# A change to a kernel

A Trainium2 kernel in raw Bass. Each change is traced through the code before it is run; then its result is given, and at the end why.

## The inputs

From the reference program:

~~~python
D_MODEL = 1024
BATCH = 1
SEQ = 1024
DEPTH = 1
ATT_HEADS = 8
ATT_KV_HEADS = 2
ATT_HEAD_DIM = 64
ATT_WIDTH = ATT_HEADS * ATT_HEAD_DIM
WINDOW = 128
ATT_BLOCK = 128
N_BUCKETS = 32
MAX_DISTANCE = 128
ML_HEADS = 4
ML_DQK = 64
ML_DV = 128
ML_WIDTH = ML_HEADS * ML_DV
ML_CHUNK = 64
CONV_K = 4
D_MIX = ATT_WIDTH + ML_WIDTH
IN_SPLITS = [ATT_WIDTH, ATT_KV_HEADS * ATT_HEAD_DIM, ATT_KV_HEADS * ATT_HEAD_DIM,
             ML_HEADS * ML_DQK, ML_HEADS * ML_DQK, ML_WIDTH, ML_WIDTH, ML_HEADS, ML_HEADS]
N_IN = sum(IN_SPLITS)
SPLIT_POINTS = [int(v) for v in np.cumsum(IN_SPLITS)[:-1]]
N_GROUPS = 4
EXPERTS_PER_GROUP = 4
N_EXPERTS = N_GROUPS * EXPERTS_PER_GROUP
TOP_K = 2
D_FF_EXPERT = 512
EPS = 1e-6
kernel_name = "hymba_swa_mlstm_hier_moe"
_drawn_inputs = setup_inputs
def setup_inputs(seed: int = 0) -> dict:
    key = jax.random.key(seed)
    ks = jax.random.split(key, 20)
    f32 = jnp.float32
    nrm = lambda k, shape, s: jax.random.normal(k, shape, f32) * s
    gate_b = jnp.concatenate([
        nrm(ks[9], (DEPTH, ML_HEADS), 0.1),
        jnp.linspace(3.0, 6.0, ML_HEADS, dtype=f32)[None, :] + nrm(ks[10], (DEPTH, ML_HEADS), 0.1)], axis=-1)
    return {
        "x": nrm(ks[0], (BATCH, SEQ, D_MODEL), 1.0),
        "rel_bias": nrm(ks[1], (N_BUCKETS, ATT_HEADS), 0.5),
        "norm_mix_g": 1.0 + nrm(ks[2], (DEPTH, D_MODEL), 0.02),
        "w_in": nrm(ks[3], (DEPTH, D_MODEL, N_IN), D_MODEL ** -0.5),
        "q_norm_g": 1.0 + nrm(ks[4], (DEPTH, ATT_HEAD_DIM), 0.02),
        "k_norm_g": 1.0 + nrm(ks[5], (DEPTH, ATT_HEAD_DIM), 0.02),
        "attn_sink": nrm(ks[6], (DEPTH, ATT_HEADS), 0.5),
        "conv_w": nrm(ks[7], (DEPTH, CONV_K, 2 * ML_HEADS * ML_DQK), CONV_K ** -0.5),
        "conv_b": nrm(ks[8], (DEPTH, 2 * ML_HEADS * ML_DQK), 0.02),
        "gate_b": gate_b,
        "mlstm_norm_g": 1.0 + nrm(ks[11], (DEPTH, ML_WIDTH), 0.02),
        "w_out": nrm(ks[12], (DEPTH, D_MIX, D_MODEL), D_MIX ** -0.5),
        "norm_ffn_g": 1.0 + nrm(ks[13], (DEPTH, D_MODEL), 0.02),
        "w_router_group": nrm(ks[14], (DEPTH, D_MODEL, N_GROUPS), D_MODEL ** -0.5),
        "b_router_group": nrm(ks[15], (DEPTH, N_GROUPS), 0.01),
        "w_router_expert": nrm(ks[16], (DEPTH, D_MODEL, N_EXPERTS), D_MODEL ** -0.5),
        "b_router_expert": nrm(ks[17], (DEPTH, N_EXPERTS), 0.01),
        "w_gate": nrm(ks[18], (DEPTH, N_EXPERTS, D_MODEL, D_FF_EXPERT), D_MODEL ** -0.5),
        "w_up": nrm(jax.random.fold_in(ks[18], 1), (DEPTH, N_EXPERTS, D_MODEL, D_FF_EXPERT), D_MODEL ** -0.5),
        "w_down": nrm(ks[19], (DEPTH, N_EXPERTS, D_FF_EXPERT, D_MODEL), D_FF_EXPERT ** -0.5),
    }
def setup_inputs(seed=0):
    import zlib
    import numpy as np
    out = dict(_drawn_inputs(seed))
    spreads = {}
    factors = {'q_norm_g': 6.43,
     'k_norm_g': 6.996,
     'attn_sink': 64.0,
     'conv_b': 2.866,
     'mlstm_norm_g': 10.103,
     'b_router_group': 62.3,
     'b_router_expert': 14.593,
     'norm_ffn_g': 3.235}
    for name, (base, spread) in spreads.items():
        noise = np.random.default_rng([zlib.crc32(name.encode()), seed]).standard_normal(out[name].shape)
        drawn = base * np.exp(spread * noise) if base else spread * noise
        out[name] = __import__('jax').numpy.asarray(drawn.astype(out[name].dtype))
    for name, factor in factors.items():
        out[name] = (out[name] * factor).astype(out[name].dtype)
    return out
~~~

## The kernel

This version passes the check below. Parts that the changes do not touch are left out, as marked.

~~~python
import concourse.bass as bass
from concourse import mybir
from contextlib import ExitStack
def hymba_layer_program(nc, x, rel_bias, norm_mix_g, w_in, q_norm_g, k_norm_g, attn_sink, conv_w, conv_b,
                        gate_b, mlstm_norm_g, w_out, norm_ffn_g, w_router_group, b_router_group,
                        w_router_expert, b_router_expert, w_gate, w_up, w_down, bucket_onehot, out):
    F32 = mybir.dt.float32
    I32 = mybir.dt.int32
    U32 = mybir.dt.uint32
    F32R = mybir.dt.float32r
    ALU = mybir.AluOpType
    ACT = mybir.ActivationFunctionType
    AX = mybir.AxisListType.X
    P = 128
    S, D = x.shape[1], x.shape[2]
    TILES = S // P
    KC = D // P
    HEADS, HD = attn_sink.shape[1], q_norm_g.shape[1]
    KVH = 2
    G = HEADS // KVH
    AW = HEADS * HD
    KVW = KVH * HD
    MH = gate_b.shape[1] // 2
    CH = conv_w.shape[2]
    TAPS = conv_w.shape[1]
    CC = CH // P
    DQK = CH // 2 // MH
    MW = mlstm_norm_g.shape[1]
    DV = MW // MH
    VE = DV + 1
    PAIRS = MH // 2
    NG = w_router_group.shape[2]
    NE = w_router_expert.shape[2]
    EPG = NE // NG
    FF = w_gate.shape[3]
    FC = FF // P
    HALF = D // 2
    EPS = 1e-6
    NEG = -1.0e30
    NBK = rel_bias.shape[0]
    RLEN = 3 * P
    MAXT = 2 * S // P + NE
    TCOLS = NE * S // P + 2
    OUTR = S + P
    x2 = x.rearrange("b s d -> (b s) d")
    ctx = ExitStack()
    with ctx:
        def sb(name, shape, dt=F32):
# ... lines 49 to 51 left out
        def sems(names):
            return [ctx.enter_context(nc.semaphore(n)) for n in names.split()]
        bias_rows = nc.dram_tensor("bias_rows", (HEADS, RLEN), F32, kind="Internal").ap()
        mix_rows = nc.dram_tensor("mix_rows", (S, D), F32, kind="Internal").ap()
        ffn_in = nc.dram_tensor("ffn_in", (OUTR, D), F32, kind="Internal").ap()
        table = nc.dram_tensor("table", (P * TCOLS, 2), F32, kind="Internal").ap()
        table_v = table.rearrange("(p a) c -> p a c", p=P)
        KVG = 2 * KVW + 2 * MH
        NIN = w_in.shape[2]
        NRES = KVG + CH
        PIECES, PW = 3 * FC, 2 * FF
# ... lines 63 to 70 left out
        wi = wres[:, :].rearrange("p (k n) -> p k n", k=KC)
# ... lines 72 to 93 left out
        gmix = sb("gmix", [P, D])
        gffn = gmix
        gq = sb("gq", [P, HD])
        gk = sb("gk", [P, HD])
        sink = sb("sink", [P, HEADS])
        cw = sb("cw", [P, TAPS, CC])
        cb = sb("cb", [P, CC])
        gb = sb("gb", [64, 1])
        gml = sb("gml", [P, MW // P])
        bias = sb("bias", [P, HEADS, 2 * P])
        rbt = sb("rbt", [NBK, HEADS + P])
        rbias = sb("rbias", [P, NG + NE])
        mhalf = sb("mhalf", [P, 16])
        eps_d, eps_hd, eps_dv = (sb(f"eps_{n}", [P, 16]) for n in ("d", "hd", "dv"))
        tick = sb("tick", [1, 32])
        ones_s = sb("ones_s", [MH, P])
        warm = sb("warm", [1, 2])
        xin = bias[:, :, :].rearrange("p h k -> p (h k)").rearrange("p (u d) -> p u d", u=2)
        ssx = sb("ssx", [P, 1])
        rsx = sb("rsx", [P, 1])
        hn = sb("hn", [P, D])
# ... lines 115 to 119 left out
        lg = sb("lg", [P, G, 2 * P])
        pr = lg
        PT = sb("PT", [P, G, 2, P])
        junk = PT[:, :, :, :].rearrange("p a b c -> p (a b c)")
# ... lines 124 to 154 left out
        brow = osg[0:HEADS, 0:RLEN]
# ... lines 156 to 163 left out
        rows = sb("rows", [P, TCOLS, 2])
# ... lines 165 to 169 left out
        slot_out = [*pieces_of(wres, 6), gmix[:, :], wres[:, 0:PW]]
        EARLY = TILES - 3
        ints = sb("ints", [P, TCOLS + TILES], I32)
        route_e = sb("route_e", [P, TILES * (NG + 1)])
        iota_f, iota_m = sb("iota_f", [P, TCOLS]), sb("iota_m", [P, NG])
# ... lines 175 to 179 left out
        slot_1h = [hn[:, i * P:(i + 1) * P] for i in range(6)]
        col_1h = [*(lg[:, :, :].rearrange("p a b -> p (a b)")[:, i * 2 * TCOLS:(i + 1) * 2 * TCOLS] for i in range(3)),
                  *(cin[:, :, :].rearrange("p a b -> p (a b)")[:, i * 2 * TCOLS:(i + 1) * 2 * TCOLS] for i in range(2)),
                  q_sb[:, 0:2 * TCOLS]]
        T0, T1, J0, J1, S0, S1, O0, X0 = [pb(f"bank_{n}") for n in "t0 t1 j0 j1 s0 s1 o0 x0".split()]
        TB = [T0, T1]
        (ld_xn, ld_x0, ld_x1, ld_gn, ld_gf, ld_mix, st_mix, ld_w0, ld_w2, ld_wr, ld_c, ld_rb, ld_bias, st_brow, st_h, st_h2,
         st_tab, st_zero) = sems("ld_xnorm ld_x0 ld_x1 ld_gain ld_gain_ffn ld_mix st_mix ld_wkvg ld_wconv ld_wrouter ld_consts ld_relbias "
                                 "ld_bias st_brow st_h st_ffn st_table st_zero")
        LDX = [ld_x0, ld_x1]
        (pool_const, pe_brow, dve_brow, pe_bias, dve_bias) = sems("pool_const pe_brow dve_brow pe_bias dve_bias")
        (pe_qkT, pe_hnT, pe_s0, pe_s1, pe_kvg, pe_g, pe_pT0, pe_pT1, pe_q, pe_pv0, pe_o, pe_cin, pe_st,
         pe_vm, pe_h, pe_u, pe_om, pe_mixT, pe_y0, pe_y1, pe_h2T, pe_r) = sems(
            "pe_qkT pe_hnT pe_s0 pe_s1 pe_kvg pe_g pe_pT0 pe_pT1 pe_q pe_pv0 pe_o pe_cin pe_st "
            "pe_vm pe_h pe_u pe_om pe_mixT pe_y0 pe_y1 pe_h2T pe_r")
        (act_v, act_qT, act_ssx, act_ln, act_hnT, act_p0, act_g, act_kvg, act_pT0, act_D, act_p1, act_q,
         act_pT1, act_cin, act_vm, act_mixT, act_qk, act_om, act_ssh, act_h2T, act_ssn) = sems(
            "act_v act_qT act_ssx act_ln act_hnT act_p0 act_g act_kvg act_pT0 act_D act_p1 act_q "
            "act_pT1 act_cin act_vm act_mixT act_qk act_om act_ssh act_h2T act_ssn")
        (dve_kg, dve_az, dve_hn, dve_nm0, dve_L0, dve_L1, dve_nm1, dve_ca, dve_hnT, dve_gT, dve_darg, dve_qg,
         dve_pT0, dve_pT1, dve_kw, dve_att, dve_sd, dve_qkn, dve_C, dve_mix, dve_mixT, dve_h,
         dve_h0, dve_hn2, dve_h2T, dve_rl, dve_cy, dve_sqk, dve_hss) = sems(
            "dve_kg dve_az dve_hn dve_nm0 dve_L0 dve_L1 dve_nm1 dve_ca dve_hnT dve_gT dve_darg dve_qg "
            "dve_pT0 dve_pT1 dve_kw dve_att dve_sd dve_qkn dve_C dve_mix dve_mixT dve_h "
            "dve_h0 dve_hn2 dve_h2T dve_rl dve_cy dve_sqk dve_hss")
        (pool_wr, pe_rp, act_rp) = sems("pool_router_pad pe_router_parts act_router_parts")
        (pool_rx, pool_rqk, pool_rhm, pool_rh, dve_const, dve_den) = sems("pool_rx pool_rqk pool_rhm pool_rh dve_const dve_den")
        (dve_chain, act_chain, pool_chain) = sems("dve_chain act_chain pool_chain")
        (dve_M, pe_pos, dve_pay, st_rows, dve_tab, dve_exps, act_exps) = sems(
            "dve_masks pe_positions dve_payload st_rows dve_tables dve_exponents act_exponentials")
        (dve_onehot, pe_late, dve_rows, dve_cols) = sems("dve_onehots pe_late_slots dve_rows dve_columns")
        (hi0, lo0, act_hnh, dve_hnl) = sems("hi_proj lo_proj act_hn_high dve_hn_low")
        ld_piece = sems(" ".join(f"ld_piece{j}" for j in range(PIECES)))
        (ld_rows, ld_g, st_y, act_hi, lo_ready_w, pe_mx, pe_gup, pe_hT, pe_dnp, act_silu, act_mx, act_hT, act_y,
         dve_mh, dve_mx, dve_hT, dve_y, pool_rowg, dve_wt) = sems(
# ... lines 215 to 222 left out
        def wait(eng, sem, value):
            if not (isinstance(value, int) and value <= 0):
                eng.wait_ge(sem, value)
# ... lines 226 to 237 left out
        def tiles(eng, body, chain=None, per_tile=0):
# ... lines 239 to 256 left out
        def tiles2(eng, body, chain=None, per_tile=0):
# ... lines 258 to 271 left out
        def lo_ready(e, i):
            return (lo_ready_w, e * PIECES + (i + 1))
# ... lines 274 to 276 left out
        def _(sp):
            w_v = w_in[0].rearrange("(k p) n -> p k n", p=P)
            a0 = AW + 2 * KVW
            def load_in(i):
# ... lines 281 to 327 stand in the diff
            def rows_of(dram, t):
                return dram[t * P:t * P + P, :] if isinstance(t, int) else dram[bass.ds(t * P, P), :]
            def load_out(i):
                sp.dma_start(slot_out[i], w_out[0, i * P:(i + 1) * P, :]).then_inc(ld_piece[i], 16)
            def load_mix(t):
                sp.wait_ge(st_mix, 16 * t + 16)
                if not (isinstance(t, int) and t == 0):
                    sp.wait_ge(pe_mixT, t)
                sp.dma_start(hn[:, :], rows_of(mix_rows, t)).then_inc(ld_mix, 16)
            def body(t, u, main, nxt, ahead):
                if main and not nxt:
                    sp.wait_ge(pe_hnT, TILES)
                    load_mix(0)
                    sp.wait_ge(pe_cin, TILES)
                    sp.wait_ge(dve_hn, TILES)
                    for i in range(OUTP):
                        if i == OUTP - 1:
                            sp.wait_ge(lo0, PIECES + 1)
                        load_out(i)
                if main and ahead:
                    sp.wait_ge(pe_hnT, t + 2)
                    sp.dma_start(hn[:, :], rows_of(x2, t + 2)).then_inc(ld_xn, 16)
                if main:
                    sp.wait_ge(dve_mix, t + 1)
                    sp.dma_start(rows_of(mix_rows, t), mix[:, :]).then_inc(st_mix, 16)
            tiles(sp, body)
            sp.wait_ge(dve_L1, TILES)
            sp.dma_start(xin[:, 0, :], x2[0:P, :]).then_inc(LDX[0], 16)
            sp.wait_ge(lo0, PIECES + OUTP)
            sp.dma_start(gffn[:, :], norm_ffn_g[0, :].partition_broadcast(P)).then_inc(ld_gf, 16)
# ... lines 358 to 360 left out
            def load_piece(e, i):
                ei = slice(e, e + 1) if isinstance(e, int) else bass.ds(e, 1)
                dst = slot[i]
                if i < 2 * FC:
                    j, w = i // 2, (wg, wu)[i % 2]
                    dst, src = dst.rearrange("p (k n) -> p k n", k=2), w[ei, :, 2 * j:2 * j + 2, :].rearrange(
                        "e p k n -> (e p) k n")
                else:
                    src = wd[ei, :, i - 2 * FC, :].rearrange("e p n -> (e p) n")
                sp.dma_start(dst, src).then_inc(ld_piece[i], 16)
            def store_ffn_in(t):
                sp.wait_ge(dve_hn2, t + 1)
                sp.dma_start(rows_of(ffn_in, t), h2[:, :]).then_inc(st_h2, 16)
            def body2(t, u, first, last):
# ... lines 375 to 378 left out
                if not last:
                    if not first:
                        sp.wait_ge(st_h, 16 * t)
                        sp.wait_ge(dve_hn2, t)
                        sp.wait_ge(act_ssh, t)
                    sp.dma_start(xin[:, 1 - u, :], rows_of(x2, t + 1)).then_inc(LDX[1 - u], 16)
# ... lines 385 to 388 left out
                sp.dma_start(rows_of(out, t), xin[:, u, :]).then_inc(st_h, 16)
# ... lines 390 to 395 left out
            sp.wait_ge(st_h, 16 * TILES)
# ... lines 397 to 399 left out
            sp.wait_ge(st_h2, 16 * TILES)
            load_piece(0, 11)
            sp.wait_ge(st_rows, 16 * 2 * EARLY)
            sp.dma_start(rows[:, :, :], table_v).then_inc(ld_rows, 16)
            sp.wait_ge(pe_mx, 1)
            with sp.Fori(1, NE) as e:
                for i in range(PIECES):
                    sp.wait_ge(*lo_ready(e - 1, i))
                    load_piece(e, i)
# ... lines 409 to 414 stand in the diff
            chain(pool.memset(flip, 0.0))
            chain(pool.affine_select(out=flip, in_=flip, compare_op=ALU.not_equal, fill=1.0,
                                     base=1 - P, pattern=[[1, P]], channel_multiplier=1))
# ... lines 418 to 424 stand in the diff
                                         base=-q * WRC, pattern=[[-1, NG + NE]], channel_multiplier=1))
            pool.memset(wr[:, :, NG + NE:], 0.0).then_inc(pool_wr, 1)
            chain(pool.memset(selh[:, :, :], 0.0))
            chain(pool.affine_select(out=selh[:, :, :], in_=selh[:, :, :], compare_op=ALU.not_equal, fill=1.0,
                                     base=0, pattern=[[-1, MH], [0, P]], channel_multiplier=1))
            chain(pool.memset(selp[:, :, :], 0.0))
# ... lines 431 to 437 stand in the diff
            chain(pool.tensor_copy(rows[:, :, 0], rows[:, :, 1].bitcast(I32)))
            pool.memset(rows[:, :, 1], 0.0).then_inc(pool_const, 1)
# ... lines 440 to 446 stand in the diff
                chain(pool.memset(z, 0.0))
            chain(pool.memset(pbias[:, :], NEG))
            pool.memset(vm[:, :, DV:VE], 1.0).then_inc(pool_const, 1)
            def pwait(sem, value):
                pool.wait_ge(sem, value)
                if not isinstance(value, int):
# ... lines 453 to 461 stand in the diff
                for t in range(EARLY):
                    for c in range(2):
                        pool.indirect_dma_start(
                            out=table, out_offset=bass.IndirectOffsetOnAxis(
                                ap=desti[:, t, c:c + 1].bitcast(U32), axis=0),
                            in_=pay[:, t, c, :], in_offset=None).then_inc(st_rows, 16)
            def body(t, u, main, nxt, ahead):
                if nxt:
                    pool.wait_ge(dve_sqk, t + 2)
                    rsqrt(rqk[:, :], ssqk[:, :], pool_rqk, eps_hd)
# ... lines 472 to 478 stand in the diff
            def body2(t, u, first, last):
                pool.wait_ge(act_ssh, t + 1)
                rsqrt(rsh[:, :], ssh[:, :], pool_rh, eps_d)
# ... lines 482 to 484 left out
            def gather():
                pool.indirect_dma_start(
                    out=xg[:, :], out_offset=None, in_=ffn_in,
                    in_offset=bass.IndirectOffsetOnAxis(ap=row_g[:, 0:1].bitcast(U32), axis=0)).then_inc(ld_g, 16)
            def scatter_add():
                pool.indirect_dma_start(
                    out=out, out_offset=bass.IndirectOffsetOnAxis(ap=row_s[:, 0:1].bitcast(U32), axis=0),
# ... lines 492 to 496 left out
            pool.wait_ge(st_h2, 16 * TILES)
# ... lines 498 to 502 left out
            pool.wait_ge(st_h, 16 * TILES)
# ... lines 504 to 531 left out
        def _(act):
# ... lines 533 to 539 left out
            def in_high(i):
                act.wait_ge(ld_piece[i], 16)
                cp(whi[:, i * PW:(i + 1) * PW], slot_in[i]).then_inc(hi0, 1)
            def out_high(i):
                act.wait_ge(ld_piece[i], 32)
                act.wait_ge(pe_om, TILES)
                act.activation(whi[:, i * PW:(i + 1) * PW], slot_out[i], ACT.Copy,
                               scale=gml[:, i - AW // P:i - AW // P + 1] if i >= AW // P else 1.0).then_inc(hi0, 1)
# ... lines 548 to 551 left out
            def route_exp(count, n):
                act.wait_ge(dve_exps, n)
                act.activation(route_e[:, 0:count * (NG + 1)], route_e[:, 0:count * (NG + 1)],
                               ACT.Exp).then_inc(act_exps, 1)
            def exps(t, r, nm_done, done):
                act.wait_ge(nm_done, t + 1)
                for j in range(G):
                    h = round_head(r, j)
# ... lines 560 to 573 stand in the diff
                    cp(qT[:, :, :].rearrange("p a b -> p (a b)"), S0[:, :]).then_inc(act_qT, 1)
                    if nxt:
# ... lines 576 to 584 left out
                    act.activation(gfz[32:32 + MH, 1, :], gfz[32:32 + MH, 1, :], ACT.Ln, bias=1.0).then_inc(act_ln, 1)
# ... lines 586 to 588 left out
                if nxt:
                    act.wait_ge(pe_kvg, t + 2)
                    wait(act, dve_qkn, t + 1)
                    if main:
                        act.wait_ge(act_v, t + 1)
# ... lines 594 to 600 stand in the diff
                    act.activation(gbm[:, 3, :], gbm[:, 2, :], ACT.Exp, bias=mprev[:, :])
                    act.activation(GT[32:32 + MH, :], GT[0:MH, :], ACT.Exp, bias=gbm[:, 2, P - 1:P])
# ... lines 603 to 606 left out
                            out_high(i)
                if nxt:
# ... lines 609 to 614 stand in the diff
                    act.wait_ge(dve_darg, t + 1)
                    act.wait_ge(dve_gT, t + 1)
                    for h in range(MH):
                        ins = act.activation(dmat[:, h, :], darg[:, h, :], ACT.Exp, bias=gT[:, h:h + 1])
# ... lines 619 to 621 left out
                    cp(PT[:, 0:2, :, :].rearrange("p a b c -> p (a b c)"), T0[:, :]).then_inc(act_pT1, 1)
                if nxt:
# ... lines 624 to 629 stand in the diff
                    for h in range(MH):
                        c = h // 2
                        ins = act.activation(junk[:, h * DV:(h + 1) * DV], (S0, S1)[h % 2][:, c * VE:c * VE + DV],
                                             ACT.Square, accum_out=hsn[:, h:h + 1])
                    ins.then_inc(act_ssn, 1)
                if nxt:
# ... lines 636 to 651 stand in the diff
                    wait(act, pe_st, t + 1)
                    for c in range(CC):
                        ins = act.activation(qk[:, c, :], cy[:, c, :], ACT.Silu, bias=cb[:, c:c + 1])
# ... lines 655 to 663 left out
            def router_parts(t):
                act.wait_ge(pe_rp, t + 1)
                cp(rpart[:, :], X0[:, 0:P]).then_inc(act_rp, 1)
            def body2(t, u, first, last):
# ... lines 668 to 676 left out
                act.activation(junk, xin[:, u, :], ACT.Square, accum_out=ssh[:, :]).then_inc(act_ssh, 1)
# ... lines 678 to 692 left out
            def hidden_hi(t, half):
                act.wait_ge(pe_hT, 2 * t + half + 1)
                wait(act, pe_dnp, FC * t)
                cp(mhh[:, 2 * half:2 * half + 2, :].rearrange("p a b -> p (a b)"),
                   (S0, X0)[half][:, 0:HF]).then_inc(act_hT, 1)
# ... lines 698 to 752 left out
        def _(pe):
            def transposes(src, dst):
                for b in range(2):
                    for i in range(4):
                        ins = pe.transpose(TB[b][:, i * P:(i + 1) * P], src[:, (4 * b + i) * P:(4 * b + i + 1) * P],
                                           ident[:, :])
                ins.then_inc(dst, 1)
# ... lines 760 to 763 left out
            def project(bank, group, done, main):
                w_h, w_l = (w[:, group * FC * PW:(group + 1) * FC * PW].rearrange("p (k n) -> p k n", k=KC)
                            for w in (whi, wlo))
                for k in range(KC):
                    if not main and k % 2 == 0:
# ... lines 769 to 777 stand in the diff
                transposes(hn, pe_mixT)
            def project_out(t, u, half):
                b, done, read = ((J0, pe_y0, dve_h0), (J1, pe_y1, dve_h))[half]
                if half == 0:
                    pe.wait_ge(dve_mixT, 2 * t + 2)
                if isinstance(t, int) and t == 0:
                    pe.wait_ge(lo0, PIECES + OUTP)
# ... lines 785 to 790 left out
                ins.then_inc(done, 1)
# ... lines 792 to 798 left out
            def body(t, u, main, nxt, ahead):
                v = 1 - u
                if nxt:
                    pe.wait_ge(dve_hn, t + 2)
# ... lines 803 to 814 left out
                def scores(r, done):
# ... lines 816 to 821 left out
                    ins.then_inc(done, 1)
                def probs_T(done):
# ... lines 824 to 827 left out
                    ins.then_inc(done, 1)
                def values(r, done):
# ... lines 830 to 834 left out
                    if done is not None:
                        ins.then_inc(done, 1)
                def conv_channels(cs):
                    for c in cs:
                        for k in range(KC):
                            ins = pe.matmul(J0[:, c * P:(c + 1) * P], wi[:, k, KVG + c * P:KVG + (c + 1) * P],
                                            hnT[:, k, :], start=(k == 0), stop=(k == KC - 1))
                    return ins
                if nxt:
# ... lines 844 to 846 left out
                    if not main:
                        pe.wait_ge(ld_w0, 32)
# ... lines 849 to 854 stand in the diff
                    scores(0, pe_s0)
                if nxt:
# ... lines 857 to 859 left out
                if main:
                    pe.wait_ge(act_qk, t + 1)
                    wait(pe, dve_C, t)
                    for c in range(PAIRS):
                        pe.transpose(X0[:, P + c * P:P + (c + 1) * P], qk[:, PAIRS + c, :], ident[:, :])
# ... lines 865 to 879 left out
                if nxt:
                    wait(pe, ld_w2, 16)
# ... lines 882 to 932 left out
                if not main and nxt:
                    pe.wait_ge(dve_brow, 1)
                    pe.wait_ge(ld_bias, 16)
# ... lines 936 to 991 left out
            pe.wait_ge(ld_wr, 32)
# ... lines 993 to 1047 left out
            def expert(e):
                first = pe.value_load(tabi[0:1, bass.ds(e + FIRST, 1)], min_val=0, max_val=MAXT - 1)
                last = pe.value_load(tabi[0:1, bass.ds(e + LAST, 1)], min_val=0, max_val=MAXT - 1)
# ... lines 1051 to 1053 left out
            with pe.Fori(0, NE) as e:
                expert(e)
# ... lines 1056 to 1064 stand in the diff
                def __init__(self, bufs):
                    self.bufs, self.i, self.at = bufs, 0, 0
                def __call__(self, n):
                    while self.at + n > self.bufs[self.i].shape[1]:
# ... lines 1069 to 1088 left out
            class Route:
# ... lines 1090 to 1118 left out
                def masks(self):
                    T_ = self.T
                    oh2, m2 = self.first_max(self.e2, EPG)
                    dve.tensor_tensor(route_e[:, T_ * NG:T_ * (NG + 1)], m2, self.m1, ALU.subtract).then_inc(dve_exps, 1)
# ... lines 1123 to 1158 left out
                def payload(self):
                    chain(dve.tensor_scalar(self.dst, self.dst, float(TCOLS), None, ALU.mult))
                    chain(dve.scalar_tensor_tensor(self.dst, self.col, -float(P * TCOLS - 1), self.dst, ALU.mult, ALU.add))
                    dve.tensor_copy(desti[:, self.a:self.b, :], self.dst).then_inc(dve_pay, 1)
# ... lines 1163 to 1187 left out
            def in_low(i):
                dve.wait_ge(hi0, i + 1)
                at = slice(i * PW, (i + 1) * PW)
                dve.tensor_tensor(wlo[:, at], slot_in[i], whi[:, at].bitcast(F32), ALU.subtract).then_inc(lo0, 1)
            def out_low(i):
                dve.wait_ge(hi0, PIECES + i + 1)
                at = slice(i * PW, (i + 1) * PW)
                g = gml[:, i - AW // P:i - AW // P + 1] if i >= AW // P else 1.0
                dve.scalar_tensor_tensor(wlo[:, at], slot_out[i], g, whi[:, at].bitcast(F32), ALU.mult,
                                         ALU.subtract).then_inc(lo0, 1)
            def logits(t, r, s_done, l_done, nm_done):
                amx_r, anm_r, aes_r, sink_r = (round_heads(a, r) for a in (amx, anm, aes, sink))
                dve.wait_ge(s_done, t + 1)
                for b, S_ in enumerate((S0, S1)):
                    sv = S_[:, :].rearrange("p (j w k) -> p j w k", j=2, w=2)
                    lv = lg[:, 2 * b:2 * b + 2, :].rearrange("p j (w k) -> p j w k", w=2)
                    bv = bias[:, b * G + r * RH:b * G + r * RH + RH, :].rearrange("p j (w k) -> p j w k", w=2)
# ... lines 1205 to 1208 left out
                dve.wait_ge(l_done, t + 1)
                chain(dve.tensor_reduce(amx_r, lg[:, :, :].rearrange("p (g j) k -> p g j k", g=KVH), AX, ALU.max))
# ... lines 1211 to 1218 stand in the diff
                    dve.tensor_copy(hnT[:, 4:8, :].rearrange("p a b -> p (a b)"), T1[:, :]).then_inc(dve_hnT, 1)
# ... lines 1220 to 1231 stand in the diff
                    dve.tensor_copy(kTw[:, u, :], S1[:, 0:P])
                    dve.tensor_scalar(giz[:, :], S1[0:MH, P:2 * P], gb[0:MH, :], None, ALU.add)
                    ins = dve.tensor_scalar(gfz[32:32 + MH, 2, :], S1[32:32 + MH, P:2 * P], gb[32:32 + MH, :], None,
# ... lines 1235 to 1264 left out
                    dve.tensor_copy(gT[:, :], X0[:, 0:68]).then_inc(dve_gT, 1)
# ... lines 1266 to 1299 left out
                if main:
# ... lines 1301 to 1313 left out
                    wait(dve, st_mix, 16 * t)
# ... lines 1315 to 1328 left out
                    dve.wait_ge(act_ssn, t + 1)
                    dve.tensor_tensor(hss[:, :], hsn[:, :], hd2[:, :], ALU.mult).then_inc(dve_hss, 1)
                    dve.wait_ge(pe_u, t + 1)
                    for c in range(PAIRS):
                        ins = dve.scalar_tensor_tensor(Cst[:, c, :], Cst[:, c, :], dec[:, c:c + 1],
                                                       X0[:, c * VE:(c + 1) * VE], ALU.mult, ALU.add)
# ... lines 1335 to 1338 left out
                    for h in range(MH):
                        c = h // 2
                        ins = dve.scalar_tensor_tensor(
# ... lines 1342 to 1347 stand in the diff
                    if not main:
                        dve.wait_ge(st_zero, 64)
                    for c in range(CC):
                        ins = dve.tensor_scalar(cy[:, c, :], cin[:, c, 0:P], cw[:, 0, c:c + 1], None, ALU.mult)
                    chain(ins)
                    for k in range(1, TAPS):
                        for c in range(CC):
                            ins = dve.scalar_tensor_tensor(cy[:, c, :], cin[:, c, k:k + P], cw[:, k, c:c + 1],
                                                           cy[:, c, :], ALU.mult, ALU.add)
# ... lines 1357 to 1372 stand in the diff
                dve.tensor_copy(h2T[:, 4:8, :].rearrange("p a b -> p (a b)"), S1[:, :]).then_inc(dve_h2T, 1)
            def router_logits(t):
                dve.wait_ge(pe_r, t + 1)
                ti = slice(t, t + 1) if isinstance(t, int) else bass.ds(t, 1)
                dve.tensor_tensor(rl[:, ti, :].rearrange("p t n -> p (t n)"), X0[:, 2 * P:2 * P + NG + NE], rbias[:, :],
                                  ALU.add).then_inc(dve_rl, 1)
            early, late = Route(0, EARLY, 1), Route(EARLY, TILES, 2)
            def body2(t, u, first, last):
# ... lines 1381 to 1403 left out
                wait(dve, st_h2, 16 * t)
# ... lines 1405 to 1410 left out
            def split_lo(e, i):
                dve.wait_ge(act_hi, e * PIECES + (i + 1))
# ... lines 1413 to 1415 left out
            dve.wait_ge(ld_gf, 16)
            chain(dve.tensor_scalar(gffn[:, :], gffn[:, :], float(D) ** 0.5, None, ALU.mult))
            dve.wait_ge(st_mix, 16 * TILES)
# ... lines 1419 to 1433 left out
            dve.tensor_copy(row_g[:, :], rows[:, 0, 0:1]).then_inc(dve_rows, 1)
# ... lines 1435 to 1561 left out
~~~

## The check

Each version is built for the chip and then run in the instruction-level simulator with its race detector on. The run must end, and the outputs must be finite and agree with the reference within bounds. A version can fail by a data race, a semaphore race, a deadlock, NaN or inf, wrong values, a read of memory that it has not written, or a refusal by the build. The simulator fills memory that was never written with NaN and refuses most reads of bytes that still belong to an earlier tile. The race detector takes semaphore waits and drains, with what follows from them, as order. Queue order serves between TensorE's matmuls and transposes, except in the row-tile case below; on another engine it does not order a compute instruction's write after an earlier compute instruction's read, whatever the distance. It also counts as data races, when nothing orders them, two engines on one PSUM bank and 32-partition quadrant, reads included; two matmuls from different row tiles of one tiling mode into one bank and quadrant; and two Pool instructions in which different Q7 cores both read or both write the same 16 partitions, the cores being counted from each operand's start partition. A wait on an engine's compute instruction covers its earlier compute instructions. Most reads of SBUF or PSUM bytes last written under another tensor's name are refused, padding included.

## Change 1, to the kernel above

~~~diff
--- before.py
+++ after.py
@@ -281,47 +281,52 @@
                 c0, j = (0, a0 + CH, a0 + CH + MW)[i // FC], i % FC
                 sp.dma_start(slot_in[i].rearrange("p (k n) -> p k n", k=2),
                              w_v[:, 2 * j:2 * j + 2, c0:c0 + FF]).then_inc(ld_piece[i], 16)
+            def load_small(pairs):
+                for src, dst in pairs:
+                    with nc.allow_non_contiguous_dma("small constants"):
+                        sp.dma_start(dst, src).then_inc(ld_c, 16)
             sp.dma_start(hn[:, :], x2[0:P, :]).then_inc(ld_xn, 16)
             sp.dma_start(gmix[:, :], norm_mix_g[0, :].partition_broadcast(P)).then_inc(ld_gn, 16)
-            sp.dma_start(rbt[:, 0:HEADS], rel_bias).then_inc(ld_rb, 16)
-            sp.dma_start(rbt[:, HEADS:], bucket_onehot).then_inc(ld_rb, 16)
             sp.dma_start(wi[:, :, 0:2 * KVW], w_v[:, :, AW:a0]).then_inc(ld_w0, 16)
             sp.dma_start(wi[:, :, 2 * KVW:KVG], w_v[:, :, NIN - 2 * MH:NIN]).then_inc(ld_w0, 16)
             for i in range(4):
                 load_in(i)
-            for src, dst in ((q_norm_g[0, :].partition_broadcast(P), gq[:, :]),
-                             (k_norm_g[0, :].partition_broadcast(P), gk[:, :]),
-                             (attn_sink[0, :].partition_broadcast(P), sink[:, :]),
-                             (mlstm_norm_g[0].rearrange("(c p) -> p c", p=P), gml[:, :]),
-                             (b_router_group[0, :].partition_broadcast(P), rbias[:, 0:NG]),
-                             (b_router_expert[0, :].partition_broadcast(P), rbias[:, NG:]),
-                             *((conv_w[0, k].rearrange("(c p) -> p c", p=P), cw[:, k, :]) for k in range(TAPS)),
-                             (conv_b[0].rearrange("(c p) -> p c", p=P), cb[:, :]),
-                             (gate_b[0, 0:MH].rearrange("(h o) -> h o", o=1), gb[0:MH, :]),
-                             (gate_b[0, MH:].rearrange("(h o) -> h o", o=1), gb[32:32 + MH, :])):
-                with nc.allow_non_contiguous_dma("small constants"):
-                    sp.dma_start(dst, src).then_inc(ld_c, 16)
+            sp.dma_start(rbt[:, 0:HEADS], rel_bias).then_inc(ld_rb, 16)
+            sp.dma_start(rbt[:, HEADS:], bucket_onehot).then_inc(ld_rb, 16)
+            sp.dma_start(wi[:, :, KVG:], w_v[:, :, a0:a0 + CH]).then_inc(ld_w2, 16)
+            sp.wait_ge(pe_hnT, 1)
+            sp.dma_start(hn[:, :], x2[P:2 * P, :]).then_inc(ld_xn, 16)
+            load_small([(q_norm_g[0, :].partition_broadcast(P), gq[:, :]),
+                        (k_norm_g[0, :].partition_broadcast(P), gk[:, :])])
+            for i in range(4, 8):
+                sp.wait_ge(lo0, i - 3)
+                load_in(i)
             sp.wait_ge(dve_brow, 1)
             sp.dma_start(bias_rows, brow[:, :]).then_inc(st_brow, 16)
+            load_small([(mlstm_norm_g[0].rearrange("(c p) -> p c", p=P), gml[:, :]),
+                        *((conv_w[0, k].rearrange("(c p) -> p c", p=P), cw[:, k, :]) for k in range(TAPS))])
+            sp.wait_ge(st_brow, 16)
+            sp.wait_ge(lo0, 6)
+            sp.dma_start(bias[:, :, :], bass.AP(tensor=bias_rows.tensor, offset=0,
+                                                ap=[[1, P], [RLEN, HEADS], [1, 2 * P]])).then_inc(ld_bias, 16)
+            for i in range(8, 10):
+                sp.wait_ge(lo0, 7 + (i - 8))
+                load_in(i)
             sp.wait_ge(pool_const, 6)
             for dst in (out, ffn_in):
                 for half in range(2):
                     sp.dma_start(dst[S:, half * HALF:(half + 1) * HALF],
                                  cy[:, :, :].rearrange("p a b -> p (a b)")).then_inc(st_zero, 16)
-            sp.dma_start(table_v, rows[:, :, :]).then_inc(st_tab, 16)
-            sp.wait_ge(pe_hnT, 1)
-            sp.dma_start(hn[:, :], x2[P:2 * P, :]).then_inc(ld_xn, 16)
-            sp.dma_start(wi[:, :, KVG:], w_v[:, :, a0:a0 + CH]).then_inc(ld_w2, 16)
-            for i in range(4, 8):
-                sp.wait_ge(lo0, i - 3)
-                load_in(i)
-            sp.wait_ge(st_brow, 16)
-            sp.wait_ge(lo0, 6)
-            sp.dma_start(bias[:, :, :], bass.AP(tensor=bias_rows.tensor, offset=0,
-                                                ap=[[1, P], [RLEN, HEADS], [1, 2 * P]])).then_inc(ld_bias, 16)
-            for i in range(8, 12):
+            for i in range(10, 12):
                 sp.wait_ge(lo0, 7 + (i - 8))
                 load_in(i)
+            load_small([(attn_sink[0, :].partition_broadcast(P), sink[:, :]),
+                        (b_router_group[0, :].partition_broadcast(P), rbias[:, 0:NG]),
+                        (b_router_expert[0, :].partition_broadcast(P), rbias[:, NG:]),
+                        (conv_b[0].rearrange("(c p) -> p c", p=P), cb[:, :]),
+                        (gate_b[0, 0:MH].rearrange("(h o) -> h o", o=1), gb[0:MH, :]),
+                        (gate_b[0, MH:].rearrange("(h o) -> h o", o=1), gb[32:32 + MH, :])])
+            sp.dma_start(table_v, rows[:, :, :]).then_inc(st_tab, 16)
             sp.wait_ge(pool_wr, 1)
             sp.dma_start(wr[:, :, 0:NG], w_router_group[0].rearrange("(p k) n -> p k n", p=P)).then_inc(ld_wr, 16)
             sp.dma_start(wr[:, :, NG:NG + NE], w_router_expert[0].rearrange("(p k) n -> p k n", p=P)).then_inc(ld_wr, 16)
@@ -409,6 +414,13 @@
         @block.gpsimd
         def _(pool):
             chain = Chain(pool, pool_chain)
+            def rsqrt(root, ss, done, add):
+                chain(pool.tensor_tensor(root, ss, add[:, 0:root.shape[1]], ALU.add))
+                pool.tensor_tensor(root, root, mhalf[:, 0:root.shape[1]], ALU.pow).then_inc(done, 1)
+            def first_rows():
+                pool.memset(warm[:, :], 0.0).then_inc(pool_const, 1)
+                pool.wait_ge(act_ssx, 1)
+                rsqrt(rsx[:, :], ssx[:, :], pool_rx, eps_d)
             chain(pool.memset(ident[:, :], 0.0))
             chain(pool.affine_select(out=ident[:, :], in_=ident[:, :], compare_op=ALU.not_equal, fill=1.0,
                                      base=0, pattern=[[-1, P]], channel_multiplier=1))
@@ -418,7 +430,9 @@
             chain(pool.memset(tri[:, :], 0.0))
             chain(pool.affine_select(out=tri[:, :], in_=tri[:, :], compare_op=ALU.is_ge, fill=NEG,
                                      base=0, pattern=[[1, P]], channel_multiplier=-1))
-            pool.memset(mhalf[:, :], -0.5).then_inc(pool_const, 1)
+            pool.memset(eps_d[:, :], D * EPS)
+            chain(pool.memset(mhalf[:, :], -0.5))
+            first_rows()
             chain(pool.memset(rsel[:, :], 0.0))
             for q in range(4):
                 chain(pool.affine_select(out=rsel[:, :], in_=rsel[:, :], compare_op=ALU.not_equal, fill=1.0,
@@ -431,7 +445,6 @@
             sv = selp[:, :, :].rearrange("h c (a b) -> h c a b", a=2)
             chain(pool.affine_select(out=sv, in_=sv, compare_op=ALU.not_equal, fill=1.0, base=0,
                                      pattern=[[-2, PAIRS], [-1, 2], [0, P // 2]], channel_multiplier=1))
-            pool.memset(warm[:, :], 0.0)
             pool.memset(ones_s[:, :], 1.0).then_inc(pool_const, 1)
             pool.memset(brow[:, :], NEG).then_inc(pool_const, 1)
             chain(pool.iota(rows[:, :, 1].bitcast(I32), pattern=[[0, TCOLS]], base=S, channel_multiplier=1))
@@ -440,7 +453,7 @@
             pool.memset(cy[:, :, :], 0.0).then_inc(pool_const, 1)
             pool.iota(ints[:, 0:TCOLS], pattern=[[1, TCOLS]], base=0, channel_multiplier=0)
             pool.iota(ints[:, TCOLS:], pattern=[[P, TILES]], base=0, channel_multiplier=1)
-            for e, n in ((eps_d, D), (eps_hd, HD), (eps_dv, DV)):
+            for e, n in ((eps_hd, HD), (eps_dv, DV)):
                 pool.memset(e[:, :], n * EPS)
             for z in (GT[:, :], gt[:, :], mprev[:, :], Cst[:, :, :], kTw[:, 1, :], vw[:, 1, :],
                       cin[:, :, 0:TAPS - 1]):
@@ -453,9 +466,6 @@
                     ticks.append(len(ticks))
                     pool.tensor_tensor(tick[:, len(ticks):len(ticks) + 1], mhalf[0:1, 0:1], mhalf[0:1, 0:1], ALU.mult)
             ticks = []
-            def rsqrt(root, ss, done, add):
-                chain(pool.tensor_tensor(root, ss, add[:, 0:root.shape[1]], ALU.add))
-                pool.tensor_tensor(root, root, mhalf[:, 0:root.shape[1]], ALU.pow).then_inc(done, 1)
             def scatter_early():
                 pool.wait_ge(st_tab, 16)
                 pool.wait_ge(dve_pay, 1)
@@ -472,7 +482,7 @@
                 if main:
                     pool.wait_ge(dve_hss, t + 1)
                     rsqrt(hrs[:, :], hss[:, :], pool_rhm, eps_dv)
-                if ahead:
+                if ahead and (main or nxt):
                     pool.wait_ge(act_ssx, t + 3)
                     rsqrt(rsx[:, :], ssx[:, :], pool_rx, eps_d)
             tiles(pool, body, chain, 3)
@@ -560,14 +570,22 @@
                     act.activation(pr[:, j, :], lg[:, j, :], ACT.Exp, bias=anm[:, h:h + 1],
                                    accum_out=asum[:, h:h + 1])
                 act.activation(round_heads(aes, r), round_heads(aes, r), ACT.Exp).then_inc(done, 1)
+            def square_rows(t, scratch):
+                act.wait_ge(ld_xn, 16 * (t + 3))
+                wait(act, dve_hn, t + 2)
+                act.activation(scratch, hn[:, :], ACT.Square, accum_out=ssx[:, :]).then_inc(act_ssx, 1)
             def body(t, u, main, nxt, ahead):
                 v = 1 - u
+                if ahead and not main and not nxt:
+                    square_rows(t, lg[:, :, :].rearrange("p a b -> p (a b)"))
                 if nxt:
                     act.wait_ge(pe_hnT, t + 2)
                     wait(act, pe_om, t + 1)
                     cp(hnT[:, 0:4, :].rearrange("p a b -> p (a b)"), T0[:, :]).then_inc(act_hnT, 1)
                     if not main:
                         hn_high(t)
+                        for i in range(4):
+                            in_high(i)
                 if main:
                     act.wait_ge(pe_qkT, t + 1)
                     wait(act, pe_s1, t)
@@ -594,7 +612,7 @@
                     cp(kvg[:, :], J0[:, 0:KVG])
                     act.activation(sqk[:, 0:KVW], J0[:, 0:KVW], ACT.Square).then_inc(act_kvg, 1)
                     if not main:
-                        for i in range(8):
+                        for i in range(4, 8):
                             in_high(i)
                 if main:
                     act.wait_ge(dve_ca, t + 1)
@@ -609,6 +627,8 @@
                     act.wait_ge(pe_q, t + 2)
                     cp(q_sb[:, :], J1[:, :])
                     act.activation(sqk[:, KVW:], J1[:, :], ACT.Square).then_inc(act_q, 1)
+                    if not main:
+                        square_rows(t, lg[:, :, :].rearrange("p a b -> p (a b)"))
                 if main:
                     act.wait_ge(pe_pT0, t + 1)
                     cp(PT[:, 0:2, :, :].rearrange("p a b c -> p (a b c)"), T0[:, :]).then_inc(act_pT0, 1)
@@ -624,6 +644,9 @@
                     act.wait_ge(pe_cin, t + 2)
                     wait(act, dve_cy, t + 1)
                     cp(cin[:, :, TAPS - 1:], J0[:, :].rearrange("p (a b) -> p a b", a=CC)).then_inc(act_cin, 1)
+                    if not main:
+                        for i in range(8, PIECES):
+                            in_high(i)
                 if main:
                     act.wait_ge(dve_den, t + 1)
                     wait(act, act_ssx, t + 2 if nxt else t + 1)
@@ -636,16 +659,9 @@
                     act.wait_ge(pe_vm, t + 2)
                     wait(act, pe_u, t + 1)
                     cp(vm[:, :, 0:DV], J1[:, :].rearrange("p (a b) -> p a b", a=MH)).then_inc(act_vm, 1)
-                if ahead:
-                    act.wait_ge(ld_xn, 16 * (t + 3))
-                    wait(act, dve_hn, t + 2)
-                    if main:
-                        act.wait_ge(act_ssn, t + 1)
-                    act.activation(junk if main else lg[:, :, :].rearrange("p a b -> p (a b)"), hn[:, :], ACT.Square,
-                                   accum_out=ssx[:, :]).then_inc(act_ssx, 1)
-                if nxt and not main:
-                    for i in range(8, PIECES):
-                        in_high(i)
+                if ahead and main:
+                    act.wait_ge(act_ssn, t + 1)
+                    square_rows(t, junk)
                 if nxt:
                     act.wait_ge(dve_cy, t + 2)
                     wait(act, dve_qg, t + 1)
@@ -769,9 +785,7 @@
                         pe.wait_ge(lo0, group * FC + k // 2 + 1)
                     ins = three(bank[:, :], mxh[:, k, :], mxl[:, k, :], w_h[:, k, :], w_l[:, k, :], k == 0, k == KC - 1)
                 ins.then_inc(done, 1)
-            pe.wait_ge(ld_rb, 32)
-            pe.matmul(X0[0:HEADS, 0:P], rbt[:, 0:HEADS], rbt[:, HEADS:], start=True, stop=True).then_inc(pe_brow, 1)
-            pe.wait_ge(pool_const, 6)
+            pe.wait_ge(pool_const, 1)
             wo_h, wo_l = (w[:, 0:OUTP * PW].rearrange("p (k n) -> p k n", k=KC) for w in (whi, wlo))
             def mix_T(t):
                 pe.wait_ge(ld_mix, 16 * (t + 1))
@@ -849,6 +863,11 @@
                     for k in range(KC):
                         ins = pe.matmul(J0[:, 0:KVG], hnT[:, k, :], wi[:, k, 0:KVG], start=(k == 0), stop=(k == KC - 1))
                     ins.then_inc(pe_kvg, 1)
+                    if not main:
+                        pe.wait_ge(ld_rb, 32)
+                        pe.matmul(X0[0:HEADS, 0:P], rbt[:, 0:HEADS], rbt[:, HEADS:], start=True, stop=True)\
+                            .then_inc(pe_brow, 1)
+                        pe.wait_ge(pool_const, 6)
                 if main:
                     pe.wait_ge(act_qT, t + 1)
                     pe.wait_ge(dve_kg, t + 1)
@@ -1056,9 +1075,6 @@
         @block.vector
         def _(dve):
             chain = Chain(dve, dve_chain)
-            dve.wait_ge(pool_const, 6)
-            dve.wait_ge(pe_brow, 1)
-            dve.tensor_copy(brow[:, P:2 * P], X0[0:HEADS, 0:P]).then_inc(dve_brow, 1)
             dve.wait_ge(ld_gn, 16)
             chain(dve.tensor_scalar(gmix[:, :], gmix[:, :], float(D) ** 0.5, None, ALU.mult))
             class Space:
@@ -1211,8 +1227,14 @@
                 chain(dve.tensor_tensor(amx_r, amx_r, sink_r, ALU.max))
                 chain(dve.tensor_scalar(anm_r, amx_r, -1.0, None, ALU.mult))
                 dve.tensor_tensor(aes_r, sink_r, anm_r, ALU.add).then_inc(nm_done, 1)
+            def norm_rows(t):
+                dve.wait_ge(pool_rx, t + 3)
+                dve.scalar_tensor_tensor(hn[:, :], hn[:, :], rsx[:, :], gmix[:, :], ALU.mult,
+                                         ALU.mult).then_inc(dve_hn, 1)
             def body(t, u, main, nxt, ahead):
                 v = 1 - u
+                if ahead and not main and not nxt:
+                    norm_rows(t)
                 if nxt:
                     dve.wait_ge(pe_hnT, t + 2)
                     wait(dve, pe_om, t + 1)
@@ -1220,12 +1242,17 @@
                     if not main:
                         hn_low(t)
                 if nxt and not main:
-                    dve.wait_ge(ld_c, 16 * (9 + TAPS))
+                    for i in range(4):
+                        in_low(i)
+                    dve.wait_ge(pool_const, 6)
+                    dve.wait_ge(pe_brow, 1)
+                    dve.tensor_copy(brow[:, P:2 * P], X0[0:HEADS, 0:P]).then_inc(dve_brow, 1)
+                    for i in range(4, 8):
+                        in_low(i)
+                    dve.wait_ge(ld_c, 16 * (3 + TAPS))
                     dve.tensor_scalar(gml[:, :], gml[:, :], float(DV) ** 0.5, None, ALU.mult)
                     dve.tensor_scalar(gk[:, :], gk[:, :], float(HD) ** 0.5, None, ALU.mult).then_inc(dve_const, 1)
                     dve.wait_ge(dve_const, 1)
-                    for i in range(8):
-                        in_low(i)
                 if main:
                     dve.wait_ge(pe_qkT, t + 1)
                     wait(dve, pe_s1, t)
@@ -1342,6 +1369,10 @@
                             mix[:, AW + h * DV:AW + (h + 1) * DV], (S0, S1)[h % 2][:, c * VE:c * VE + DV],
                             hrr[:, h:h + 1], osg[:, h * DV:(h + 1) * DV], ALU.mult, ALU.mult)
                     ins.then_inc(dve_mix, 1)
+                if nxt and not main:
+                    for i in range(8, 10):
+                        in_low(i)
+                    norm_rows(t)
                 if nxt:
                     dve.wait_ge(act_cin, t + 2)
                     wait(dve, act_qk, t + 1)
@@ -1357,16 +1388,15 @@
                         chain(ins)
                     dve.tensor_copy(cin[:, :, 0:TAPS - 1], cin[:, :, P:P + TAPS - 1]).then_inc(dve_cy, 1)
                 if nxt and not main:
+                    for i in range(10, PIECES):
+                        in_low(i)
+                    dve.wait_ge(ld_c, 16 * (9 + TAPS))
                     dve.wait_ge(pe_bias, 1)
                     for b, bank in enumerate((S0, S1, O0, X0)):
                         ins = dve.tensor_copy(bias[:, 2 * b:2 * b + 2, :].rearrange("p h k -> p (h k)"), bank[:, :])
                     ins.then_inc(dve_bias, 1)
-                    for i in range(8, PIECES):
-                        in_low(i)
-                if ahead:
-                    dve.wait_ge(pool_rx, t + 3)
-                    dve.scalar_tensor_tensor(hn[:, :], hn[:, :], rsx[:, :], gmix[:, :], ALU.mult,
-                                             ALU.mult).then_inc(dve_hn, 1)
+                if ahead and main:
+                    norm_rows(t)
             tiles(dve, body, chain, 21)
             def h2T_half(t):
                 dve.wait_ge(pe_h2T, t + 1)
~~~

### Trace

1. The diff, hunk by hunk.
- SP: the small loads split into three `load_small` groups, all on `ld_c`. `rbt`, `wi[:, :, KVG:]`, the second `hn` row tile, the bias load and the `table_v` store move. Piece loads become 4-7, 8-9, 10-11.
- Pool: `rsqrt` moves up. `first_rows` computes `rsx` early, and its `warm` memset takes the `pool_const` increment that `mhalf` had. `eps_d` is set early. The `ahead` rsqrt becomes `ahead and (main or nxt)`.
- ACT: `square_rows` runs at the start for tile 0, after `act_q` in the prologue and at the old place in main trips. `in_high` splits 0-3, 4-7, 8-11.
- PE: start waits only `pool_const` 1. The `brow` matmul into `X0[0:HEADS, 0:P]` moves behind `pe_kvg`.
- DVE: `brow` copy moves between `in_low(3)` and `in_low(4)`. The `ld_c` wait becomes 16*(3+TAPS), with a second wait of 16*(9+TAPS) late. `norm_rows` is factored out. `in_low` splits 0-3, 4-7, 8-9, 10-11.

2. `ld_c` counts. TAPS = 4. Group 1 is `gq`, `gk` (2 DMAs, 32). Group 2 is `gml` plus 4 `cw` rows (5 DMAs, total 112). Group 3 is `sink`, two `rbias` parts, `cb`, two `gb` parts (6 DMAs, total 208). The DVE waits are 16*7 = 112 and 16*13 = 208. Both totals agree with the groups.

3. Can the wait of 112 be met by group 3's increments, with group 2 still in flight? The Trainium skill's DMA page says two DMAs sharing one semaphore can fill each other's count. SP issues group 3 after `load_in(11)`, behind `sp.wait_ge(lo0, 10)`. The tenth `lo0` increment is `in_low(9)`, which DVE issues after `dve.wait_ge(ld_c, 16 * (3 + TAPS))`. So at that wait only seven DMAs can have incremented `ld_c`. Closed.

4. Pool counts. Before: `mhalf` 1, `ones_s` 2, `brow` 3, `rows` 4, `cy` 5, `vm` 6. After: `warm` 1, then the same five. Six still holds. `pool_const` 1 follows the chained `ident` instructions, so PE's reduced start wait covers `ident`. `eps_d` precedes the chained `mhalf`, whose wait covers earlier Pool instructions, before `rsqrt` reads it. Closed.

5. Deadlock in the prologue? `first_rows` needs `act_ssx` 1, which `square_rows(-2)` gives after `ld_xn` 16. `norm_rows(-2)` needs `pool_rx` 1 and gives `dve_hn` 1, then PE gives `pe_hnT` 1. ACT then runs `in_high(0..3)`, whose loads stand ahead of every SP wait. DVE does `in_low(0..3)` and waits `pe_brow`, which needs only `ld_rb` 32 and PE past `pe_kvg`. SP's `load_in(4..7)` need `lo0` 1 to 4, all given before the `brow` wait. ACT `in_high(4..7)` follow `pe_kvg`, and DVE `in_low(4..7)` follow those. The bias DMA needs `st_brow` 16 and `lo0` 6. `load_in(8)` needs `lo0` 7 and `load_in(9)` needs 8. `load_in(10)` and `(11)` need 9 and 10, which `in_low(8)` and `in_low(9)` give before the convolution's `st_zero` wait. The zero stores stand before `load_in(10)` and need `pool_const` 6. No cycle in the printed lines.

6. `hn` and `rsx` for tile 1. The load is behind `pe_hnT` 1. `square_rows(-1)` waits `ld_xn` 32 and `dve_hn` 1, so the DVE reader of the previous `rsx` is done before `act_ssx` 2. Pool then gives `pool_rx` 2 and DVE's `norm_rows(-1)` waits `t + 3` = 2. Closed. The scratch is `lg`; whether a piece slot lies in `lg` depends on the omitted definition of `slot_in`.

7. Who reads group 3's data first, and behind what?
- `sink` is read in `logits`, a main part, after DVE's wait of 208. Ordered.
- `gb` is read on DVE beside `kTw[:, u, :]`, in the block under `dve.wait_ge(pe_qkT, t + 1)` and `if main`. That follows the prologue's 208 wait. Ordered.
- `rbias` is read in `router_logits`, later still. Ordered.
- `cb` is read on ACT: `act.activation(qk[:, c, :], cy[:, c, :], ACT.Silu, bias=cb[:, c:c + 1])`, inside `if nxt`, so also in the prologue with t = -1.

8. Is the prologue's `cb` read ordered after its load? The printed waits before it are `act.wait_ge(dve_cy, t + 2)`, i.e. `dve_cy` 1, then `wait(act, dve_qg, 0)` and `wait(act, pe_st, 0)`, both dropped as value 0. So the order must come through `dve_cy` 1 or an earlier ACT wait.
Before the change, DVE waited `ld_c` 16*(9+TAPS) before anything in the convolution, so `dve_cy` 1 implied that `cb` had landed. After it, DVE's order is: wait 112, `in_low(4..7)` already done, `in_low(8..9)`, `norm_rows`, convolution, `tensor_copy(cin ...).then_inc(dve_cy, 1)`, `in_low(10..11)`, and only then `dve.wait_ge(ld_c, 16 * (9 + TAPS))`. `dve_cy` 1 therefore carries only 112, which covers `gq`, `gk`, `gml`, `cw` and not `cb`.

9. Does another ACT wait supply it? `in_high(11)` waits `ld_piece[11]` 16. SP issues that load before group 3, so its completion says nothing about later DMAs; the Trainium skill's DMA page says DMAs on one queue are not ordered, and only the full completion count says data has landed. `st_zero` 64, behind `dve_cy`, belongs to stores issued before `load_in(10)`. `pe_vm` 1 comes from matmuls on `whi` and `wlo`, with waits on `lo0`, not on `ld_c`. ACT lines 533-539 and a few others are omitted; no printed ACT line waits `ld_c`, and an ACT wait of 208 would have been redundant in the old order.
So the DMA write of `cb` and ACT's read of it are unordered.

10. How it shows. `cb` is the fourth of six small DMAs issued right behind piece 11, while ACT still has `in_high(11)`, the `vm` copy and the `dve_cy` wait to go. The write may land shortly before or after the read. If it lands first, the values are right and the detector still finds no order: a data race. If it lands later, the read meets unwritten NaN bytes, or is flagged as a race as well.

11. Remaining places. `cw` is in group 2, covered by the 112 wait before the convolution. `X0` for `brow`: DVE's copy of `X0` gives `dve_brow` before PE's bias matmuls, which wait `dve_brow` 1. The conv's `cy` writes still wait `st_zero` 64. `table_v` reads `rows` after `pool_const` 6. These close.

12. Weighing. One fault stands: `cb` is read in the prologue's Silu without its load's completion being waited for, on every schedule, since the `ld_c` 208 wait moved behind `dve_cy`. The forecast is a data race on `cb` between SP's DMA and ACT; an unwritten read is the second possibility.

Verdict before the run: it fails with a data race (chance of passing: 6 in 100).

### Result

The version failed with a data race.

~~~text
RaceCondition: Single-core race (core 0)
READ(cb) without proper synchronization with prior op WRITE(cb) that updates ld_consts to 176, but this READ only waited on ld_consts >= 112. The prior op is SDMA packets on HWDGE queue of SP (qSPDynamicHW) engines 0,1,2,3,4,5,6,7,8,9,10,11,12,13,14,15 (#36 on engine 0).
Prior Instruction I-101 :  SP DMACopy out=[dt.float32@cb_set:[[4, 128], [1, 4], [1, 1]]] in=[dt.float32@in_conv_b_dram_set:[[1, 128], [128, 4], [1, 1]]] queue=qSPDynamicHW mode=Copy oob_is_err=True cce_op=AluOpType.bypass single_packet=False ant_dge_precooked=True  update:S[ld_consts]+=16
Current Instruction I-1073 : ACT Activation wait:S[dve_cy]>=1 out=[dt.float32@qk_set:[[512, 128], [1, 128]]] in=[dt.float32@cy_set:[[512, 128], [1, 128]], dt.float32@cb_set:[[4, 128], [1, 1]], 1, 0] func=ActivationFunctionType.Silu 
~~~

## Trying a fix

Step 8 found this fault: the message's `dve_cy` >= 1 carries `ld_consts` >= 112, but `cb`'s DMA raises `ld_consts` to 176. A repair must put `cb` inside that first `ld_c` wait; moving its load into the second group keeps the late loads of `sink`, `rbias` and `gb`.

~~~diff
--- before.py
+++ after.py
@@ -305,5 +305,6 @@
             sp.dma_start(bias_rows, brow[:, :]).then_inc(st_brow, 16)
             load_small([(mlstm_norm_g[0].rearrange("(c p) -> p c", p=P), gml[:, :]),
-                        *((conv_w[0, k].rearrange("(c p) -> p c", p=P), cw[:, k, :]) for k in range(TAPS))])
+                        *((conv_w[0, k].rearrange("(c p) -> p c", p=P), cw[:, k, :]) for k in range(TAPS)),
+                        (conv_b[0].rearrange("(c p) -> p c", p=P), cb[:, :])])
             sp.wait_ge(st_brow, 16)
             sp.wait_ge(lo0, 6)
@@ -324,5 +325,4 @@
                         (b_router_group[0, :].partition_broadcast(P), rbias[:, 0:NG]),
                         (b_router_expert[0, :].partition_broadcast(P), rbias[:, NG:]),
-                        (conv_b[0].rearrange("(c p) -> p c", p=P), cb[:, :]),
                         (gate_b[0, 0:MH].rearrange("(h o) -> h o", o=1), gb[0:MH, :]),
                         (gate_b[0, MH:].rearrange("(h o) -> h o", o=1), gb[32:32 + MH, :])])
@@ -1250,5 +1250,5 @@
                     for i in range(4, 8):
                         in_low(i)
-                    dve.wait_ge(ld_c, 16 * (3 + TAPS))
+                    dve.wait_ge(ld_c, 16 * (4 + TAPS))
                     dve.tensor_scalar(gml[:, :], gml[:, :], float(DV) ** 0.5, None, ALU.mult)
                     dve.tensor_scalar(gk[:, :], gk[:, :], float(HD) ** 0.5, None, ALU.mult).then_inc(dve_const, 1)
~~~

The first two groups now hold eight DMAs, so the wait for 128 covers `cb`, and `dve_cy` 1 passes that to ACT's Silu. The five later DMAs still bring `ld_c` to 208 and still stand behind `lo0` 10, so they cannot fill the first count. No new cycle arises, since the second group needs only `dve_brow`. The main risk is a hidden fault in the left-out slots or in the `lg` scratch. Chance of passing: 80 in 100.

The patched version passed the check.

The run confirms that the early wait now covers `cb`, and the check found no second fault; the patched version was not run on a chip. The patch cures the fault. It gives up only the late load of `cb`, and DVE's early wait takes in one more DMA. "A repair must put `cb` inside that first `ld_c` wait" is too strong: a wait on ACT for `ld_c` 208 before the prologue's Silu would also order the read and keep `cb` late (not run).

## Why change 1 failed

The deciding rule is the DMA page's of the Trainium skill: data has landed only once the full completion count arrives, and DMAs on one queue do not order each other. Before the change, the wait for all the small constants stood ahead of the convolution and protected this same Silu line. A chip could read stale `cb` bytes, so this is harm there too (not run).

The trace in hindsight. The forecast was right, and step 8 decided it. The result settles step 9's doubt over unprinted ACT lines: none supplied the missing wait. Step 7's "Ordered" for `sink` rests on the unprinted call of `logits`. Step 5 finds no cycle in printed lines only, and step 6 leaves the `slot_in` overlap open; the patched version completing without a race supports both in the simulator.

To carry over. When one wait for a batch of constant loads is split into an early and a late wait, list every reader of each constant on every engine, and check that the count it waits for, itself or through other semaphores, includes that constant's own load and cannot be reached without it.
